# A change to a kernel

A Trainium2 kernel in raw Bass. Each change is traced through the code before it is run; then its result is given, and at the end why.

## The inputs

From the reference program:

~~~python
D_MODEL = 1024
BATCH = 1
SEQ = 1024
DEPTH = 2
DEC_BATCH = 8
DEC_SEQ = 8
PAST_LEN = 4096
PAGE_SIZE = 128
N_META = 16
W_A = D_MODEL // 4
W_B = D_MODEL // 4
W_C = D_MODEL // 2
D_MIX = W_A + W_B + W_C
H_A = 4
BW_A = W_A // H_A
CONV_W = 4
LRU_C = 8.0
HD_B = 64
H_B = W_B // HD_B
LORA_W = 32
LORA_A = 32
GN_EPS = 64e-5
H_C = 8
V_DIM = W_C // H_C
NOPE_DIM = 64
ROPE_DIM = 32
Q_RANK = D_MODEL // 4
KV_RANK = D_MODEL // 4
ROPE_THETA = 10000.0
Q_BLOCK = 128
ATTN_SCALE = (NOPE_DIM + ROPE_DIM) ** -0.5
DN_ALPHA = (2 * DEPTH) ** 0.25
DN_BETA = (8 * DEPTH) ** -0.25
_SEG = (W_A, W_A, W_B, W_B, Q_RANK, KV_RANK, ROPE_DIM, W_C)
D_IN = sum(_SEG)
SPLIT_IDX = tuple(int(i) for i in np.cumsum(_SEG)[:-1])
F32 = jnp.float32
NEG_INF = -1e30
kernel_name = 'hymba_rglru_rwkv7_mla_step'
~~~

The reference program's inputs, by name, type and shape:

~~~text
x_prompt: float32 [1, 1024, 1024]
x_sample: float32 [8, 8, 1024]
cache_ckv: float32 [2, 320, 128, 256]
cache_krope: float32 [2, 320, 128, 32]
state_conv: float32 [2, 8, 3, 256]
state_lru: float32 [2, 8, 256]
state_shift: float32 [2, 8, 256]
state_wkv: float32 [2, 8, 4, 64, 64]
page_table: int32 [8, 32]
meta_tokens: float32 [16, 1024]
w_in: float32 [2, 1024, 2080]
conv_w: float32 [2, 4, 256]
conv_b: float32 [2, 256]
lru_wr: float32 [2, 4, 64, 64]
lru_br: float32 [2, 256]
lru_wi: float32 [2, 4, 64, 64]
lru_bi: float32 [2, 256]
lru_lambda: float32 [2, 256]
rk_mix: float32 [2, 5, 256]
rk_wr: float32 [2, 256, 256]
rk_wk: float32 [2, 256, 256]
rk_wv: float32 [2, 256, 256]
rk_w0: float32 [2, 256]
rk_w1: float32 [2, 256, 32]
rk_w2: float32 [2, 32, 256]
rk_a0: float32 [2, 256]
rk_a1: float32 [2, 256, 32]
rk_a2: float32 [2, 32, 256]
rk_kk: float32 [2, 256]
rk_ka: float32 [2, 256]
rk_rk: float32 [2, 4, 64]
rk_gn_g: float32 [2, 256]
rk_gn_b: float32 [2, 256]
q_norm: float32 [2, 256]
kv_norm: float32 [2, 256]
w_uq: float32 [2, 256, 768]
w_uk: float32 [2, 256, 8, 64]
w_uv: float32 [2, 256, 8, 64]
w_out: float32 [2, 1024, 1024]
ln_g: float32 [2, 1024]
ln_b: float32 [2, 1024]
~~~

## The kernel

This version passes the check below. Parts that the changes do not touch are left out, as marked.

~~~python
from contextlib import ExitStack
import numpy as np
import concourse.bass as bass
# ... lines 4 to 9 stand in the diff
P = 128
DEPTH = 2
D = 1024
DK = D // P
N_META, SEQ = 16, 1024
TP = N_META + SEQ
NB, TS = 8, 8
NS = NB * TS
T = TP + NS
NG = 3
G = T // NG
# ... lines 21 to 27 left out
H_C, NOPE, ROPE, VD = 8, 64, 32, 64
R = 256
PAGE, N_PAGES, N_POOL = 128, 32, 320
PAST = PAGE * N_PAGES
SCALE = (NOPE + ROPE) ** -0.5
# ... lines 33 to 43 left out
RROWS = RT * P
# ... lines 45 to 48 left out
    PF[_n] = sum(w for _, w in PF.values()), _w
NPF = sum(w for _, w in PF.values())
PR = ["w0", "a0", "kk", "ka", "rk", "gn_g", "gn_b"]
C_ID, C_MD, C_ME, C_MS, C_MI, C_B32, C_ONE, C_GT, C_CAUS = range(9)
C_SQ = 9 * P
C_ROPE = C_SQ
C_ROW = C_ROPE + T
# ... lines 56 to 61 stand in the diff
    j = np.arange(P)[None, :]
    sq = [i == j,
          (i < j) & (i // 16 == j // 16),
          (i // 32 == j // 32) & (i // 16 < j // 16),
          (i < j) & (i // 32 == j // 32),
          (i <= j) & (i // 32 == j // 32),
# ... lines 68 to 72 left out
    c[:, C_CAUS * P:C_SQ] = np.where(j <= i, 0.0, NEG)
    half = ROPE // 2
    inv = np.power(np.float32(10000.0), np.float32(-2.0) * np.arange(half, dtype=np.float32) / np.float32(ROPE))
    pos = np.concatenate([np.arange(TP), np.tile(PAST + np.arange(TS), NB)]).astype(np.float32)
    ang = (pos[None, :] * inv.astype(np.float32)[:, None]).astype(np.float32).astype(np.float64)
    cos, sin = np.cos(ang), np.sin(ang)
    c[64:96, C_ROPE:C_ROPE + T] = np.concatenate([cos, cos])
    c[96:128, C_ROPE:C_ROPE + T] = np.concatenate([-sin, sin])
    row = np.arange(RROWS)
    held = (row < TP) | ((row >= RS0) & ((row - RS0) % CH < TS))
    c[:, C_ROW:C_ROW + RT] = held.reshape(RT, P).T
    t = np.arange(NS)[None, :] % TS
# ... lines 85 to 90 stand in the diff
    at, out = 0, []
    for shape in shapes:
        n = int(np.prod(shape))
        v = work[:, at:at + n]
        at += n
        if len(shape) == 2:
            v = v.rearrange("p (a b) -> p a b", a=shape[0])
        elif len(shape) == 3:
            v = v.rearrange("p (a b c) -> p a b c", a=shape[0], b=shape[1])
        elif len(shape) == 4:
            v = v.rearrange("p (a b c d) -> p a b c d", a=shape[0], b=shape[1], c=shape[2])
        out.append(v)
    assert at <= WORK, at
    return out
# ... lines 105 to 109 left out
def decoder(nc, consts, xT, x_tok, w_z, lru_w, pf, prow, lnrow, sconv, slru, sshift,
            swkv, rk_w, rk_w1, rk_w2, wuq, wuk, wukT, wuv, w_out, cache_ckv,
            cache_kr, pages_at, xres, o_ckv, o_kr, o_conv, o_lru, o_shift, o_wkv):
    ctx = ExitStack()
    with ctx:
# ... lines 115 to 119 left out
        m.wuk, m.wukT, m.wuv, m.w_out, m.cache_ckv, m.cache_kr, m.pages_at = \
            wuk, wukT, wuv, w_out, cache_ckv, cache_kr, pages_at
        m.xres, m.o_ckv, m.o_kr, m.o_conv, m.o_lru, m.o_shift, m.o_wkv = \
            xres, o_ckv, o_kr, o_conv, o_lru, o_shift, o_wkv
        def sb(name, shape, dt=F32):
            return ctx.enter_context(nc.sbuf_tensor(name, shape, dt))
        m.layer_sems = []
        def sem(name, per_layer=True):
            s = ctx.enter_context(nc.semaphore(name))
            if per_layer:
                m.layer_sems.append(s.num)
            return s
        m.sem = sem
        m.psum = ctx.enter_context(nc.psum_tensor("psum", [P, 8, 512], F32))
        m.bank = [m.psum[:, i, :] for i in range(8)]
        m.const = sb("const_sb", [P, C_N])
        m.mixed = sb("mixed", [P, DK, T])
        m.ub = sb("ub", [P, 2, 1 + RROWS])
        m.cq = sb("cq", [P, 2, T])
        m.ckv = sb("ckv", [P, 2, T])
        m.kr = sb("kr", [P, T])
        m.qlat = sb("qlat", [P, 2, H_C, NS])
# ... lines 142 to 148 stand in the diff
        with nc.Block() as block:
# ... lines 150 to 160 stand in the diff
        with nc.Fori(0, DEPTH) as layer:
            m.layer = layer
            for build in BLOCKS:
                build(nc, m)
            lo, hi = min(m.layer_sems), max(m.layer_sems)
            assert sorted(m.layer_sems) == list(range(lo, hi + 1))
# ... lines 167 to 172 left out
def project_block(nc, m):
    sem, layer, const = m.sem, m.layer, m.const
# ... lines 175 to 195 left out
    UA = CX + TP + NB * (CX + TS)
    xT, w_ring, ua, xc, r_sb, i_sb, th, lru_w, slru, lam, c8, hend, shift, shend, root = carve(
        m.work, (DK, T), (2, DK, 640), (2, UA), (2, T), (2, T), (2, T), (2, T), (2, 2, P), (2, NB), (8, 2),
        (2, 2), (2, 1 + NB), (2, NB), (2, 1 + NB), (2, G))
    sq = m.qlat[:, :, :, :].rearrange("p a b c -> p (a b c)")[:, 0:2 * G].rearrange("p (a b) -> p a b", a=2)
# ... lines 201 to 206 left out
    one = const[:, C_ONE * P:(C_ONE + 1) * P]
# ... lines 208 to 212 left out
    with nc.Block() as block:
        @block.sync
        def _(sp):
            sp.dma_start(m.pfs[:, :], m.pf[layer]).then_inc(s_par, 16)
            for i in range(4):
# ... lines 218 to 221 left out
                sp.dma_start(w_ring[:, i % 2, :, 0:hi - lo], m.w_z[layer, :, :, lo:hi]).then_inc(s_w[i], 16)
                if i == 0:
                    sp.dma_start(lru_w, m.lru_w[layer]).then_inc(s_par, 16)
                    sp.dma_start(slru, m.slru[layer]).then_inc(s_par, 16)
                    sp.dma_start(shift, m.sshift[layer]).then_inc(s_par, 16)
                    for b2 in range(2):
                        sp.dma_start(ua_s[b2][:, :, 0:CX], m.sconv[layer, :, b2]).then_inc(s_par, 16)
            sp.wait_ge(s_ze, Z_TILES.index("ub1") + 1)
            n = 0
            for b2 in range(2):
                sp.dma_start(m.o_conv[layer, :, b2, 0:1, :], ua[:, b2, TP:TP + CX]
                             .rearrange("p (o t) -> p o t", o=1)).then_inc(s_out, 16)
                sp.dma_start(m.o_conv[layer, :, b2, 1:1 + NB, :], ua_s[b2][:, :, TS:TS + CX]).then_inc(s_out, 16)
                n += 2
            sp.wait_ge(s_shift, 1)
            sp.dma_start(m.o_shift[layer], shend).then_inc(s_out, 16)
            sp.wait_ge(s_root, NG)
            sp.dma_start(m.o_ckv[layer], ckv[:, :, :]).then_inc(s_out, 16)
            sp.wait_ge(s_kr, 1)
            sp.dma_start(m.o_kr[layer], kr[64:64 + ROPE, :]).then_inc(s_out, 16)
            sp.wait_ge(s_h, 2)
            sp.dma_start(m.o_lru[layer], hend).then_inc(s_out, 16)
            sp.wait_ge(s_out, 16 * (n + 4))
        @block.gpsimd
        def _(pool):
            pool.wait_ge(s_par, N_PAR)
            for b in range(2):
                nc.gpsimd.tensor_copy(ub_h[b][:, :, 0:1], shift[:, b, :].rearrange("p (s o) -> p s o", o=1))
            for i, x in enumerate((ckv, cq)):
                pool.wait_ge(s_ze, Z_TILES.index(("ckv1", "cq1")[i]) + 1)
                for n in range(NG):
                    if i or n:
                        pool.wait_ge(s_aux, AUX_AT["norm", i] + n)
                    for b in range(2):
                        nc.gpsimd.tensor_tensor(sq[:, b, :], x[:, b, span(n)], x[:, b, span(n)],
                                                ALU.mult).then_inc(s_sq, 1)
            pool.wait_ge(s_ze, Z_TILES.index("ub1") + 1)
            for b in range(2):
                nc.gpsimd.tensor_copy(shend[:, b, 0:1], ub[:, b, TP:TP + 1])
                last = nc.gpsimd.tensor_copy(shend[:, b, 1:1 + NB].rearrange("p (s o) -> p s o", o=1),
                                             ub_s[b][:, :, TS - 1:TS])
            last.then_inc(s_shift, 1)
# ... lines 264 to 295 left out
        def _(act):
# ... lines 297 to 302 left out
            for job, i in Z_JOBS:
# ... lines 304 to 348 left out
                if job == "norm":
                    for n in range(NG):
# ... lines 351 to 354 left out
                        nc.scalar.activation(root[:, k % 2, :], aux[(AUX_AT[job, i] + n) % 2][:, 0:G], ACT.Sqrt,
                                             scale=1.0 / R, bias=const[:, C_EPS:C_EPS + 1]).then_inc(s_auxe, 1)
        @block.vector
        def _(dve):
# ... lines 359 to 365 left out
            nc.vector.tensor_scalar(lam[:, 2, :], lam[:, 1, :], 1.0, None, ALU.add).then_inc(s_c8, 1)
            dve.wait_ge(s_lam, 3)
            nc.vector.tensor_scalar(lam[:, 4, :], lam[:, 2, :], -1.0, 1e-30, ALU.add, ALU.max).then_inc(s_c8, 1)
# ... lines 369 to 375 left out
            nc.vector.tensor_tensor(lam[:, 7, :], lam[:, 5, :], lam[:, 6, :], ALU.add).then_inc(s_c8, 1)
# ... lines 377 to 395 left out
            nc.vector.tensor_tensor(kr[64:96, :], kr[64:96, :], mixed[64:96, 5, :], ALU.add).then_inc(s_kr, 1)
# ... lines 397 to 414 left out
            for b in range(2):
# ... lines 416 to 427 left out
                nc.vector.tensor_copy(hend[:, b, 1:1 + NB].rearrange("p (s o) -> p s o", o=1),
                                      smp(xc[:, b, :])[:, :, TS - 1:TS]).then_inc(s_h, 1)
# ... lines 430 to 444 left out
def rwkv_block(nc, m):
    sem, layer, const = m.sem, m.layer, m.const
# ... lines 447 to 487 left out
     akv, wt, u, o1, ob, stats, mv, on) = carve(
# ... lines 489 to 493 left out
    ident = const[:, 0:P]
# ... lines 495 to 517 left out
    with nc.Block() as block:
        @block.sync
        def _(sp):
            for dst, src in ((rkw, m.rk_w), (w1, m.rk_w1), (w2[0:LORA], m.rk_w2), (prow, m.prow), (s_in, m.swkv)):
                sp.dma_start(dst, src[layer]).then_inc(s_ld, 16)
            sp.wait_ge(s_state, RT * P // CH + 1)
            sp.dma_start(m.o_wkv[layer], s_out).then_inc(s_sto, 16)
            sp.wait_ge(s_sto, 16)
        @block.gpsimd
        def _(pool):
            chain = [0]
            def link(ins):
                chain[0] += 1
                ins.then_inc(s_pool, 1)
                pool.wait_ge(s_pool, chain[0])
            def keys(t, _):
                pool.wait_ge(s_ss, t + 1)
                nc.gpsimd.tensor_tensor(ss[:, 1, :], ss[:, 0, :], const[:, C_EPS + 1:C_EPS + 2]
                                        .to_broadcast([P, 4]), ALU.pow).then_inc(s_rn, 1)
                pool.wait_ge(s_km, t + 1)
                pool.wait_ge(s_p, t + 1)
                b = t % 2
                link(nc.gpsimd.tensor_tensor(rk, r_sb, km, ALU.mult))
                nc.gpsimd.tensor_tensor(rk, rk, prm(4), ALU.mult)
                nc.gpsimd.tensor_tensor(bh[:, b], bb, dec[:, 3], ALU.mult)
                nc.gpsimd.tensor_tensor(kh[:, b], km, dec[:, 3], ALU.mult)
                nc.gpsimd.tensor_tensor(rt, r_sb, dec[:, 0], ALU.mult).then_inc(s_pk, 1)
            def norm(t, _):
                pool.wait_ge(s_var, t + 1)
                nc.gpsimd.tensor_tensor(mv[:, :, 3], mv[:, :, 2], const[:, C_EPS + 1:C_EPS + 2]
                                        .to_broadcast([P, 4]), ALU.pow).then_inc(s_gr, 1)
            pool.wait_ge(s_ld, 16 * 5)
            run({"keys": keys, "norm": norm})
        @block.tensor
        def _(pe):
# ... lines 553 to 670 left out
            def wts(t, hf):
                pe.wait_ge(s_ev["wu"], 2 * t + hf + 1)
                nc.tensor.transpose(bank[2 + hf][:, 0:P], wu[:, hf, 0, :], ident).then_inc(s_pe["wt"], 1)
# ... lines 674 to 723 left out
        def _(act):
            bank = m.bank
            def proj(t, _):
                act.wait_ge(s_lo1, t + 1)
                nc.scalar.activation(tw[0:LORA, 0, :], bank[5][0:LORA, 0:P], ACT.Tanh)
                nc.scalar.copy(tw[0:LORA, 1, :], bank[5][0:LORA, P:2 * P]).then_inc(s_lo1e, 1)
# ... lines 730 to 735 left out
                nc.scalar.copy(v_sb[:, t % 2], bank[7][:, 0:WA]).then_inc(s_rkve, 1)
# ... lines 737 to 746 left out
            def flip(t, _):
                act.wait_ge(s_fl, t + 1)
                nc.scalar.copy(fm[:, t % 2, 0, :], bank[5]).then_inc(s_fla, 1)
# ... lines 750 to 754 left out
            def take(name, to, w=2 * P):
                def stage(t, hf):
                    act.wait_ge(s_pe[name], 2 * t + hf + 1)
                    dst = to[:, hf].rearrange("p a b -> p (a b)") if w > P else to[:, hf]
                    nc.scalar.copy(dst, bank[2 + hf][:, 0:w]).then_inc(s_ev[name], 1)
# ... lines 760 to 769 left out
        def _(dve):
# ... lines 771 to 787 left out
            def lora(t, _):
                dve.wait_ge(s_lo2, t + 1)
                nc.vector.tensor_tensor(wa, bank[5], prm(0, 2), ALU.add).then_inc(s_lo2e, 1)
# ... lines 791 to 836 left out
            def turn(t, hf):
                dve.wait_ge(s_prode, 2 * t + hf + 1)
                nc.vector.tensor_tensor(z[:, hf, 0, :].rearrange("p (a n) -> p a n", a=2), ndt[:, hf],
                                        halves(ident), ALU.add).then_inc(s_z0, 1)
            def factor(name, zi, turned, before):
                def stage(t, hf):
                    dve.wait_ge(before, 2 * t + hf + 1)
                    dve.wait_ge(s_pe[name], 2 * t + hf + 1)
                    at = 0
                    if turned is not None:
                        nc.vector.tensor_copy(turned[:, hf].rearrange("p a b -> p (a b)"), bank[2 + hf][:, 0:2 * P])
                        at = 2 * P
                    nc.vector.tensor_tensor(z[:, hf, zi + 1, :], z[:, hf, zi, :], bank[2 + hf][:, at:at + 2 * P],
                                            ALU.add).then_inc(s_ev[name], 1)
                return stage
            def wus(t, hf):
                dve.wait_ge(s_pe["wu"], 2 * t + hf + 1)
                nc.vector.tensor_tensor(wu[:, hf].rearrange("p a b -> p (a b)"), y[:, hf].rearrange("p a b -> p (a b)"),
                                        bank[2 + hf][:, 0:2 * P], ALU.add).then_inc(s_ev["wu"], 1)
            def read(t, c):
# ... lines 857 to 859 left out
                nc.vector.tensor_tensor(
                    u[rows].rearrange("p f (b j) -> p b f j", b=2),
                    m.psum[rows, 0:2, 0:P].rearrange("p b (f j) -> p b f j", f=2),
                    wu[rows, :, 1, :].rearrange("p f (b j) -> p b f j", b=2), ALU.add).then_inc(s_u, 1)
# ... lines 864 to 871 left out
            def norm(t, _):
# ... lines 873 to 881 left out
                nc.vector.tensor_scalar(mv[:, :, 2], mv[:, :, 1], GN_EPS, None, ALU.add).then_inc(s_var, 1)
# ... lines 883 to 889 left out
                nc.vector.tensor_tensor(on, ob, bonus[:, t % 2], ALU.add).then_inc(s_on, 1)
# ... lines 891 to 911 left out
def prompt_block(nc, m):
    sem, layer, const = m.sem, m.layer, m.const
# ... lines 914 to 935 left out
    wuq, wuk, wuv, wukT, val, kt, qt, pr, pT, o_sb, mx, sm, rt, rsum = carve(
        m.work, (2, H_C, P), (2, H_C * NOPE), (2, H_C * VD), (H_C, R), (RT_P, H_C * VD), (2, T), (2, T),
        (2, 9 * P), (2, 9 * P), (RT_P, H_C * VD), (2,), (4,), (2, G), (2, 4))
    ident = const[:, 0:P]
# ... lines 940 to 995 left out
    def weigh(pe, h, t):
        i = n_q * h + t
        lo, n = Q_TILES[t]
        pe.wait_ge(s_p, i + 1)
        at = group_at(h, t)
        for g in range(n_groups(t)):
            if at + g >= 2:
                pe.wait_ge(s_pte, at + g - 1)
            for c in range(4 * g, min(4 * g + 4, t + 1)):
                w = Q_TILES[c][1]
                last = nc.tensor.transpose(m.bank[4 + (at + g) % 2][0:w, (c % 4) * P:(c % 4) * P + n],
                                           pr[0:n, i % 2, c * P:c * P + w], ident[0:n, 0:n])
            last.then_inc(s_pt, 1)
        if i >= 2:
            pe.wait_ge(s_oe, i - 1)
        out = m.bank[6 + i % 2][0:n, 0:VD]
        for c in range(t + 1):
            pe.wait_ge(s_pte, at + c // 4 + 1)
            w = Q_TILES[c][1]
            last = nc.tensor.matmul(out, pT[0:w, i % 2, c * P:c * P + n], val[0:w, c, h * VD:(h + 1) * VD],
                                    start=c == 0, stop=c == t)
        last.then_inc(s_o, 1)
# ... lines 1018 to 1031 left out
    def finish(dve, link, h, t):
        i = n_q * h + t
        lo, n = Q_TILES[t]
        for g in range(n_groups(t)):
            at = group_at(h, t) + g
            dve.wait_ge(s_pt, at + 1)
# ... lines 1038 to 1054 left out
    with nc.Block() as block:
        @block.sync
        def _(sp):
            sp.dma_start(wuv, m.wuv[layer]).then_inc(s_wt, 16)
            sp.dma_start(wuk, m.wuk[layer]).then_inc(s_wt, 16)
            sp.dma_start(wuq, m.wuq[layer].rearrange("p k (h n) -> p k h n", h=H_C)).then_inc(s_wt, 16)
            sp.dma_start(wukT[0:NOPE], m.wukT[layer]).then_inc(s_wt, 16)
        @block.tensor
        def _(pe):
            pe.wait_ge(s_wt, N_W)
            for t, (lo, n) in enumerate(Q_TILES):
                if t >= 2:
                    pe.wait_ge(s_ve, t - 1)
                for k in range(2):
                    last = nc.tensor.matmul(m.bank[6 + t % 2][0:n, :], ckv[:, k, lo:lo + n], wuv[:, k, :],
                                            start=k == 0, stop=k == 1)
                last.then_inc(s_v, 1)
            pe.wait_ge(s_ve, n_q)
            for h in range(H_C):
                project(pe, h)
                scores(pe, h, 0)
                for t in range(n_q):
                    if t + 1 < n_q:
                        scores(pe, h, t + 1)
                    weigh(pe, h, t)
            for t, (lo, n) in enumerate(Q_TILES):
                pe.wait_ge(s_oe, n_q * (H_C - 1) + t + 1)
                if t >= 2:
                    pe.wait_ge(s_yte, t - 1)
                for k in range(4):
                    last = nc.tensor.transpose(m.bank[t % 2][:, k * P:k * P + n],
                                               o_sb[0:n, t, k * P:k * P + P], ident[0:n, 0:n])
                last.then_inc(s_yt, 1)
        @block.scalar
        def _(act):
            for t, (lo, n) in enumerate(Q_TILES):
                act.wait_ge(s_v, t + 1)
                nc.scalar.copy(val[0:n, t, :], m.bank[6 + t % 2][0:n, :]).then_inc(s_ve, 1)
            for h in range(H_C):
                if h % 2 == 0:
                    act.wait_ge(s_k, h // 2 + 1)
                    for j in range(2):
                        for n in range(NG):
                            last = nc.scalar.copy(kt[0:NOPE, j, span(n)], k_bank[n][j * NOPE:(j + 1) * NOPE, 0:G])
                    last.then_inc(s_ke, 1)
                act.wait_ge(s_q, h + 1)
                for n in range(NG):
                    last = nc.scalar.copy(qt[0:NOPE, h % 2, span(n)], q_bank[n][0:NOPE, 0:G])
                last.then_inc(s_qe, 1)
                act.wait_ge(s_ql, h + 1)
                nc.scalar.copy(m.qlat[:, :, h, :], m.bank[6 + n_q * h % 2][:, 0:2 * NS]
# ... lines 1106 to 1117 left out
        @block.vector
        def _(dve):
# ... lines 1120 to 1126 left out
            for h in range(H_C):
                dve.wait_ge(s_q, h + 1)
                for n in range(NG):
                    rope = const[:, C_ROPE + n * G:C_ROPE + (n + 1) * G]
                    nc.vector.tensor_tensor(qt[64:96, h % 2, span(n)], q_bank[n][64:96, 0:G], rope[64:96], ALU.mult)
                    link(nc.vector.tensor_tensor(rt[64:96, n % 2, :], q_bank[n][96:P, 0:G], rope[96:P], ALU.mult))
                    last = nc.vector.tensor_tensor(qt[64:96, h % 2, span(n)], qt[64:96, h % 2, span(n)],
                                                   rt[64:96, n % 2, :], ALU.add)
                last.then_inc(s_qd, 1)
                dve.wait_ge(s_qd, h + 1)
                nc.vector.tensor_copy(m.qr[:, h, :], qt[64:96, h % 2, TP:T])
                for t in range(n_q):
                    maxima(dve, link, h, t)
                    if t >= 1:
                        finish(dve, link, h, t - 1)
                finish(dve, link, h, n_q - 1)
            for t, (lo, n) in enumerate(Q_TILES):
                dve.wait_ge(s_yt, t + 1)
# ... lines 1145 to 1156 stand in the diff
    s_ker = sem("s_ker")
    s_sc = sem("s_sc")
    s_sce = sem("s_sce")
    s_m1 = sem("s_m1")
    s_md = sem("s_md")
    s_mb = sem("s_mb")
    s_mbe = sem("s_mbe")
    s_sub = sem("s_sub")
    s_e = sem("s_e")
    s_sum = sem("s_sum")
    s_l = sem("s_l")
    s_li = sem("s_li")
    s_ol = sem("s_ol")
    s_ole = sem("s_ole")
    s_yc = sem("s_yc")
    s_yce = sem("s_yce")
# ... lines 1173 to 1184 stand in the diff
    def q_of(b):
# ... lines 1186 to 1203 stand in the diff
        pe.wait_ge(s_kea, i + 1)
        pe.wait_ge(s_ked, i + 1)
        pe.wait_ge(s_ker, i + 1)
# ... lines 1207 to 1217 stand in the diff
        pe.wait_ge(s_sce, n)
        for k in range(2):
            nc.tensor.matmul(m.bank[6][0:TS, 0:NS], ckv[:, k, TP + b * TS:TP + (b + 1) * TS],
                             qlat[:, k, :, q_of(b)], start=k == 0, stop=False)
        nc.tensor.matmul(m.bank[6][0:TS, 0:NS], krl[0:ROPE, b * TS:(b + 1) * TS], qr[:, :, q_of(b)],
                         start=False, stop=True).then_inc(s_sc, 1)
    def turn_max(pe, b):
        pe.wait_ge(s_m1, b + 1)
        if b >= 1:
            pe.wait_ge(s_ole, b)
        nc.tensor.transpose(m.bank[7][0:NS, 0:P], m1, ident)
        for k in range(2):
            last = nc.tensor.transpose(m.bank[7][0:TS, P + k * P:P + (k + 1) * P],
                                       ckv[:, k, TP + b * TS:TP + (b + 1) * TS], ident)
        last.then_inc(s_nk, 1)
    def spread_max(pe, b):
# ... lines 1234 to 1248 stand in the diff
        i = N_G * b + g
        dve.wait_ge(s_kt, i + 1)
        if i >= 2:
            dve.wait_ge(s_sc, (N_G + 1) * ((i - 2) // N_G) + (i - 2) % N_G + 1)
        base = 3 * (i % 2)
        nc.vector.tensor_copy(ktc[:, i % 2, 4:8, :], m.bank[base + 1][:, :].rearrange("p (k n) -> p k n", k=4)) \
            .then_inc(s_ked, 1)
    def scores_out(dve, b, g):
        n = (N_G + 1) * b + g
        dve.wait_ge(s_sc, n + 1)
        if g == 0 and b >= 2:
# ... lines 1260 to 1304 stand in the diff
                if h >= 2:
                    pe.wait_ge(s_yce, h - 1)
                j = 64 * (h % 2)
                for k in range(2):
                    last = nc.tensor.matmul(m.bank[h % 2][j:j + VD, 0:NS], wuv[:, k, h * VD:(h + 1) * VD],
                                            olat[:, k, h, :], start=k == 0, stop=k == 1)
                last.then_inc(s_yc, 1)
        @block.scalar
        def _(act):
            def spread_out(b):
                act.wait_ge(s_mb, b + 1)
                nc.scalar.copy(mbc[:, b % 2, :], m.bank[7][:, 0:NS]).then_inc(s_mbe, 1)
            def probabilities(b):
                act.wait_ge(s_sub, b + 1)
                nc.scalar.activation(st[:, b % 2, :, :], st[:, b % 2, :, :], ACT.Exp, scale=SCALE).then_inc(s_e, 1)
            for i in range(N_G * NB):
                act.wait_ge(s_kt, i + 1)
                if i >= 2:
                    act.wait_ge(s_sc, (N_G + 1) * ((i - 2) // N_G) + (i - 2) % N_G + 1)
# ... lines 1324 to 1331 stand in the diff
                    probabilities(i // N_G - 1)
            spread_out(NB - 1)
            probabilities(NB - 1)
        @block.vector
        def _(dve):
            chain = [0]
# ... lines 1338 to 1343 left out
            def maxima(b):
                n = (N_G + 1) * b + N_G
                dve.wait_ge(s_sc, n + 1)
                own = st[:, b % 2, N_PAGES, :]
                link(nc.vector.tensor_copy(own, const[:, C_NEW:C_NEW + NS]))
                nc.vector.tensor_tensor(own[0:TS], m.bank[6][0:TS, 0:NS], own[0:TS], ALU.add).then_inc(s_sce, 1)
                dve.wait_ge(s_sce, n + 1)
                nc.vector.tensor_reduce(m1, by_query(st[:, b % 2]), AX, ALU.max).then_inc(s_m1, 1)
            def diagonal(b):
                dve.wait_ge(s_nk, b + 1)
                link(nc.vector.tensor_reduce(m2[0:NS, 0:1], m.bank[7][0:NS, 0:P], AX, ALU.max))
                nc.vector.tensor_scalar(mdiag[0:NS, :], ident[0:NS, 0:NS], m2[0:NS, 0:1], None,
                                        ALU.mult).then_inc(s_md, 1)
                nc.vector.tensor_copy(newk[0:TS, :], m.bank[7][0:TS, P:3 * P]).then_inc(s_nke, 1)
            def subtract(b):
                dve.wait_ge(s_mbe, b + 1)
                nc.vector.tensor_tensor(st[:, b % 2], st[:, b % 2],
                                        mbc[:, b % 2:b % 2 + 1, :].to_broadcast([P, NK, NS]),
                                        ALU.subtract).then_inc(s_sub, 1)
            def sums(b):
                dve.wait_ge(s_e, b + 1)
                nc.vector.tensor_reduce(ssum, by_query(st[:, b % 2]), AX, ALU.add).then_inc(s_sum, 1)
            def latents(b):
                dve.wait_ge(s_ol, b + 1)
                link(nc.vector.reciprocal(linv, m.bank[7][:, 2 * NS:3 * NS]))
                nc.vector.tensor_tensor(olat[:, :, :, q_of(b)], m.bank[7][:, 0:2 * NS]
                                        .rearrange("p (k h t) -> p k h t", k=2, h=H_C),
# ... lines 1371 to 1376 stand in the diff
                    i = N_G * b + g
                    if i + 1 < N_G * NB:
# ... lines 1379 to 1385 stand in the diff
            diagonal(NB - 1)
            subtract(NB - 1)
            sums(NB - 1)
            latents(NB - 1)
            for h in range(H_C):
                dve.wait_ge(s_yc, h + 1)
# ... lines 1392 to 1397 stand in the diff
    s_wo = [sem(f"s_wo{i}") for i in range(2)]
    s_ln = sem("s_ln")
    s_x = [sem(f"s_x{i}") for i in range(2)]
    s_y = sem("s_y")
    s_ye = sem("s_ye")
    s_var = sem("s_var")
# ... lines 1404 to 1410 left out
    xT, wo, lnr, xin, h, stats, mv = carve(
        m.work, (DK, T), (DK, D), (2, D), (2, D), (2, D), (2, 6), (2, 4))
    yb = [m.bank[0:2], m.bank[2:4]]
    tb = [m.bank[4:6], m.bank[6:8]]
    ident = const[:, 0:P]
    n_t = len(TOK_TILES)
    def store(sp, t):
        lo, n = TOK_TILES[t]
        sp.wait_ge(s_hn, t + 1)
        sp.dma_start(m.xres[layer + 1, lo:lo + n, :], h[0:n, t % 2, :]).then_inc(s_st[t % 2], 16)
    with nc.Block() as block:
        @block.sync
        def _(sp):
            for i in range(2):
                sp.dma_start(wo[:, :, i * 512:i * 512 + 512], m.w_out[layer, :, :, i * 512:i * 512 + 512]) \
                    .then_inc(s_wo[i], 16)
            sp.dma_start(lnr, m.lnrow[layer]).then_inc(s_ln, 16)
            for t, (lo, n) in enumerate(TOK_TILES):
                if t >= 2:
                    sp.wait_ge(s_ye, t - 1)
                sp.dma_start(xin[0:n, t % 2, :], m.xres[layer, lo:lo + n, :]).then_inc(s_x[t % 2], 16)
                if t >= 1:
                    store(sp, t - 1)
            store(sp, n_t - 1)
            sp.wait_ge(s_st[0], 16 * ((n_t + 1) // 2))
            sp.wait_ge(s_st[1], 16 * (n_t // 2))
        @block.tensor
        def _(pe):
            def transposes(t):
                lo, n = TOK_TILES[t]
                pe.wait_ge(s_hn, t + 1)
                for half in range(2):
                    if t >= 2:
                        pe.wait_ge(s_tre, 2 * (t - 2) + half + 1)
                    for k in range(4):
                        b = 4 * half + k
                        last = nc.tensor.transpose(tb[t % 2][half][:, k * P:k * P + n],
                                                   h[0:n, t % 2, b * P:b * P + P], ident[0:n, 0:n])
                    last.then_inc(s_tr, 1)
            for t, (lo, n) in enumerate(TOK_TILES):
                if t >= 2:
                    pe.wait_ge(s_ye, t - 1)
                for half in range(2):
                    pe.wait_ge(s_wo[half], 16)
                    for k in range(DK):
                        last = nc.tensor.matmul(yb[t % 2][half][0:n, :], m.mixed[:, k, lo:lo + n],
                                                wo[:, k, half * 512:half * 512 + 512], start=k == 0, stop=k == DK - 1)
                last.then_inc(s_y, 1)
                if t >= 1:
                    transposes(t - 1)
            transposes(n_t - 1)
        @block.scalar
        def _(act):
            for t, (lo, n) in enumerate(TOK_TILES):
                for half in range(2):
                    act.wait_ge(s_tr, 2 * t + half + 1)
                    nc.scalar.copy(xT[:, 4 * half:4 * half + 4, lo:lo + n],
                                   tb[t % 2][half][:, :].rearrange("p (k n) -> p k n", k=4)[:, :, 0:n]) \
                        .then_inc(s_tre, 1)
        @block.gpsimd
        def _(pool):
            for t, (lo, n) in enumerate(TOK_TILES):
                pool.wait_ge(s_var, t + 1)
                nc.gpsimd.tensor_tensor(mv[0:n, t % 2, 3:4], mv[0:n, t % 2, 2:3],
                                        const[0:n, C_EPS + 1:C_EPS + 2], ALU.pow).then_inc(s_rstd, 1)
                pool.wait_ge(s_gain, t + 1)
                nc.gpsimd.tensor_tensor(h[0:n, t % 2, :], h[0:n, t % 2, :], lnr[0:n, 1, :],
                                        ALU.add).then_inc(s_hn, 1)
        @block.vector
        def _(dve):
# ... lines 1481 to 1486 left out
            for t, (lo, n) in enumerate(TOK_TILES):
# ... lines 1488 to 1503 left out
                nc.vector.tensor_scalar(mv[0:n, b, 2:3], mv[0:n, b, 1:2], 1e-5, None, ALU.add).then_inc(s_var, 1)
# ... lines 1505 to 1509 left out
def kernel(**inputs):
# ... lines 1511 to 1515 left out
    L, f32 = DEPTH, _np.float32
    def feat(a):
        a = _np.moveaxis(a, -1, 0)
        return _np.moveaxis(a.reshape((2, P) + a.shape[1:]), 0, 1)
    def stack(f):
        return _np.ascontiguousarray(_np.stack([f(i) for i in range(L)]))
    def rows(a):
        return a.reshape(-1, P, a.shape[-1]).transpose(1, 0, 2)
    x_all = _np.concatenate([x["meta_tokens"], x["x_prompt"][0], x["x_sample"].reshape(NS, D)])
    seg = _np.cumsum([0, 256, 256, 256, 256, 256, 256, 32, 512])
    ua, ga, ub, gb, cq, ckv, kr, gc = [_np.arange(a, b) for a, b in zip(seg[:-1], seg[1:])]
    swap = _np.concatenate([_np.arange(ROPE // 2, ROPE), _np.arange(ROPE // 2)])
    cols = _np.concatenate([ua, kr, kr[swap], ckv, cq, ub, ga, gb, gc])
    head = _np.concatenate([_np.arange(NOPE + ROPE), NOPE + swap])
    qcols = _np.concatenate([h * (NOPE + ROPE) + head for h in range(H_C)])
    def lru(i):
        w = _np.zeros((P, 2, 2, P), f32)
# ... lines 1533 to 1537 left out
    def params(i):
        parts = [x["conv_w"][i].reshape(CW, 2, P).transpose(2, 0, 1).reshape(P, -1)]
        parts += [x[n][i].reshape(2, P).T for n in ("conv_b", "lru_br", "lru_bi", "lru_lambda")]
        parts += [x["rk_mix"][i].reshape(5, 2, P).transpose(2, 0, 1).reshape(P, -1)]
        parts += [x[n][i].reshape(2, P).T for n in ("q_norm", "kv_norm")]
        return _np.concatenate(parts, axis=1)
    def prow(i):
        r = _np.stack([x["rk_" + n][i].reshape(-1) for n in PR])
        return _np.broadcast_to(r, (P,) + r.shape)
    arrays = {
        "consts": constants(),
        "xT": _np.ascontiguousarray(x_all.T.reshape(DK, P, T).transpose(1, 0, 2)),
# ... lines 1550 to 1554 left out
        "lnrow": stack(lambda i: _np.broadcast_to(_np.stack([x["ln_g"][i], x["ln_b"][i]]), (P, 2, D))),
# ... lines 1556 to 1558 left out
        "swkv": stack(lambda i: x["state_wkv"][i].reshape(NB, 2, 2, HD, HD).transpose(2, 4, 0, 1, 3)
                      .reshape(P, NB, 2, HD)),
        "rk_w": stack(lambda i: _np.stack([rows(x[n][i]) for n in ("rk_wr", "rk_wk", "rk_wv")], axis=2)),
        "rk_w1": stack(lambda i: rows(_np.concatenate([x["rk_w1"][i], x["rk_a1"][i]], axis=1))),
        "rk_w2": stack(lambda i: _np.stack([x["rk_w2"][i], x["rk_a2"][i]], axis=1)),
        "wuq": stack(lambda i: rows(x["w_uq"][i][:, qcols])),
        "wuk": stack(lambda i: rows(x["w_uk"][i].reshape(R, -1))),
# ... lines 1566 to 1574 stand in the diff
        "o_lru": (L, P, 2, 1 + NB), "o_shift": (L, P, 2, 1 + NB), "o_wkv": (L, P, 1 + NB, 2, HD),
    }
    nc = _bacc.Bacc("TRN2", target_bir_lowering=False, num_devices=1)
    args = {n: nc.dram_tensor(n, a.shape, _mybir.dt.from_np(a.dtype), kind="ExternalInput").ap()
            for n, a in arrays.items()}
    for n, shape in outs.items():
        args[n] = nc.dram_tensor(n, shape, F32, kind="ExternalOutput").ap()
    decoder(nc, **args)
    r = _run(nc, [arrays], core_ids=[0]).results[0]
    y = r["xres"][L]
    ckv = r["o_ckv"].transpose(0, 3, 2, 1).reshape(L, T, R)
    krope = r["o_kr"].transpose(0, 2, 1)
    conv = r["o_conv"].transpose(0, 3, 4, 2, 1).reshape(L, 1 + NB, CW - 1, WA)
    lru_h = r["o_lru"].transpose(0, 3, 2, 1).reshape(L, 1 + NB, WA)
    shift = r["o_shift"].transpose(0, 3, 2, 1).reshape(L, 1 + NB, WA)
    wkv = r["o_wkv"].reshape(L, 2, HD, 1 + NB, 2, HD).transpose(0, 3, 4, 1, 5, 2).reshape(L, 1 + NB, H_B, HD, HD)
    def split(a):
        return a[:, None, :TP], a[:, TP:].reshape(L, NB, TS, a.shape[-1])
    p_ckv, s_ckv = split(ckv)
    p_kr, s_kr = split(krope)
    return (y[None, N_META:TP], y[TP:].reshape(NB, TS, D), p_ckv, p_kr, conv[:, :1], lru_h[:, :1], shift[:, :1],
            wkv[:, :1], s_ckv, s_kr, conv[:, 1:], lru_h[:, 1:], shift[:, 1:], wkv[:, 1:])
~~~

## The check

Each version is built for the chip and then run in the instruction-level simulator with its race detector on. The run must end, and the outputs must be finite and agree with the reference within bounds. A version can fail by a data race, a semaphore race, a deadlock, NaN or inf, wrong values, a read of memory that it has not written, or a refusal by the build. The simulator fills memory that was never written with NaN and refuses most reads of bytes that still belong to an earlier tile.

## Change 1, to the kernel above

~~~diff
--- before.py
+++ after.py
@@ -4,6 +4,7 @@
 from concourse import mybir
 F32 = mybir.dt.float32
 I32 = mybir.dt.int32
+U32 = mybir.dt.uint32
 ALU = mybir.AluOpType
 ACT = mybir.ActivationFunctionType
 AX = mybir.AxisListType.X
@@ -56,6 +57,7 @@
 C_NEW = C_ROW + RT
 C_EPS = C_NEW + NS
 C_N = C_EPS + 4
+KEYS = 4
 def constants():
     c = np.zeros((P, C_N), np.float32)
     i = np.arange(P)[:, None]
@@ -85,6 +87,7 @@
     c[:, C_NEW:C_NEW + NS] = np.where((i < TS) & (i <= t), 0.0, NEG)
     c[:, C_EPS] = 1e-6
     c[:, C_EPS + 1] = -0.5
+    c[:, C_EPS + 2] = np.arange(P) % (PAGE // KEYS)
     return c
 WORK = 31800
 def carve(work, *shapes):
@@ -142,7 +145,8 @@
         m.qr = sb("qr", [ROPE, H_C, NS])
         m.pfs = sb("pfs", [P, NPF])
         m.work = sb("work", [P, WORK])
-        m.pages = sb("pages", [1, NB * N_PAGES], I32)
+        m.pages = sb("pages", [P, NB * N_PAGES // KEYS], U32)
+        pages_in = sb("pages_in", [P, NB * N_PAGES // KEYS], I32)
         s_const = sem("s_const", False)
         s_copy = sem("s_copy", False)
         xT_sb, = carve(m.work, (DK, T))
@@ -150,11 +154,16 @@
             @block.sync
             def _(sp):
                 sp.dma_start(m.const[:, :], m.consts).then_inc(s_const, 16)
-                sp.dma_start(m.pages[:, :], m.pages_at).then_inc(s_const, 16)
+                sp.dma_start(pages_in[:, :], m.pages_at).then_inc(s_const, 16)
                 sp.dma_start(m.xres[0], m.x_tok).then_inc(s_copy, 16)
                 sp.dma_start(xT_sb, m.xT).then_inc(s_const, 16)
                 sp.wait_ge(s_const, 48)
                 sp.wait_ge(s_copy, 16)
+            @block.vector
+            def _(dve):
+                dve.wait_ge(s_const, 48)
+                nc.vector.tensor_scalar(m.pages[:, :], pages_in[:, :], float(PAGE // KEYS),
+                                        m.const[:, C_EPS + 2:C_EPS + 3], ALU.mult, ALU.add)
             @block.gpsimd
             def _(pool):
                 nc.gpsimd.memset(m.ub[:, :, :], 0.0)
@@ -1145,12 +1154,12 @@
                 y = m.mixed[:, 4:8, lo:lo + n]
                 nc.vector.tensor_tensor(y, y, m.bank[t % 2][:, :].rearrange("p (k n) -> p k n", k=4)[:, :, 0:n],
                                         ALU.mult).then_inc(s_yte, 1)
-PG = 4
+PG = KEYS
 N_G = N_PAGES // PG
 def sample_block(nc, m):
     sem, layer, const = m.sem, m.layer, m.const
     s_wv = sem("s_wv")
-    s_pg = [[sem(f"s_pg{i}{g}") for g in range(2)] for i in range(2)]
+    s_pg = [[sem(f"s_pg{i}{g}") for g in range(N_G // 2)] for i in range(2)]
     s_kt = sem("s_kt")
     s_kea = sem("s_kea")
     s_ked = sem("s_ked")
@@ -1173,12 +1182,13 @@
     s_nk = sem("s_nk")
     s_nke = sem("s_nke")
     s_krl = sem("s_krl")
+    s_qrr = sem("s_qrr")
+    s_wd = sem("s_wd")
     s_dve = sem("s_dve4")
-    KW = R + ROPE
     NK = N_PAGES + 1
-    pages, st, ktc, ktr, wuv, newk, olat, m1, mdiag, mbc, ssum, linv, m2, krl = carve(
-        m.work, (2, N_PAGES, KW), (2, NK, NS), (2, 2 * PG, P), (2, PG, P), (2, H_C * VD), (R,),
-        (2, H_C, NS), (NS,), (NS,), (2, NS), (NS,), (NS,), (2,), (NS,))
+    pgc, pgr, st, ktc, ktr, wuv, newk, olat, m1, mdiag, mbc, ssum, linv, m2, krl, qrr = carve(
+        m.work, (2, N_G, PG * R), (2, N_G, PG * ROPE), (2, NK, NS), (2, 2 * PG, P), (2, P), (2, H_C * VD), (R,),
+        (2, H_C, NS), (NS,), (NS,), (2, NS), (NS,), (NS,), (2,), (NS,), (NB, PG * NS))
     ident = const[:, 0:P]
     one = const[:, C_ONE * P:(C_ONE + 1) * P]
     qlat, qr, ckv, kr = m.qlat, m.qr, m.ckv, m.kr
@@ -1186,18 +1196,17 @@
         return slice(b * TS, (b + 1) * TS)
     def transposes(pe, b, g):
         i = N_G * b + g
-        pe.wait_ge(s_pg[b % 2][g // (N_G // 2)], 16 * PG * N_G // 2 * 2 * (b // 2 + 1))
+        pe.wait_ge(s_pg[b % 2][g // 2], 4 * 16 * (b // 2 + 1))
         if i >= 2:
             pe.wait_ge(s_kea, i - 1)
             pe.wait_ge(s_ked, i - 1)
             pe.wait_ge(s_ker, i - 1)
         base = 3 * (i % 2)
         for j in range(PG):
-            pg = PG * g + j
             for k in range(2):
                 nc.tensor.transpose(m.bank[base + j // 2][:, (2 * (j % 2) + k) * P:(2 * (j % 2) + k + 1) * P],
-                                    pages[:, b % 2, pg, k * P:(k + 1) * P], ident)
-            last = nc.tensor.transpose(m.bank[base + 2][0:ROPE, j * P:(j + 1) * P], pages[:, b % 2, pg, R:KW], ident)
+                                    pgc[:, b % 2, g, j * R + k * P:j * R + (k + 1) * P], ident)
+        last = nc.tensor.transpose(m.bank[base + 2][:, 0:P], pgr[:, b % 2, g, :], ident)
         last.then_inc(s_kt, 1)
     def scores(pe, b, g):
         i = N_G * b + g
@@ -1207,11 +1216,13 @@
         n = (N_G + 1) * b + g
         if n >= 1:
             pe.wait_ge(s_sce, n)
+        nc.tensor.matmul(m.bank[6][:, 0:PG * NS], ktr[:, i % 2, :], qrr[:, b, :], start=True, stop=False,
+                         skip_group_check=True)
         for j in range(PG):
             out = m.bank[6][:, j * NS:(j + 1) * NS]
             for k in range(2):
-                nc.tensor.matmul(out, ktc[:, i % 2, 2 * j + k, :], qlat[:, k, :, q_of(b)], start=k == 0, stop=False)
-            last = nc.tensor.matmul(out, ktr[0:ROPE, i % 2, j, :], qr[:, :, q_of(b)], start=False, stop=True)
+                last = nc.tensor.matmul(out, ktc[:, i % 2, 2 * j + k, :], qlat[:, k, :, q_of(b)], start=False,
+                                        stop=k == 1, skip_group_check=True)
         last.then_inc(s_sc, 1)
     def own_scores(pe, b):
         n = (N_G + 1) * b + N_G
@@ -1234,15 +1245,23 @@
         pe.wait_ge(s_md, b + 1)
         pe.wait_ge(s_nke, b + 1)
         nc.tensor.matmul(m.bank[7][:, 0:NS], one[0:NS, :], mdiag[0:NS, :], start=True, stop=True).then_inc(s_mb, 1)
-    def weigh(pe, b):
-        pe.wait_ge(s_mbe, b + 1)
-        pe.wait_ge(s_e, b + 1)
+    def weigh(pe, b, g):
+        if g == 0:
+            pe.wait_ge(s_mbe, b + 1)
+            pe.wait_ge(s_e, b + 1)
+        for q in (g, g + 1):
+            for j in range(PG):
+                for k in range(2):
+                    last = nc.tensor.matmul(m.bank[7][:, k * NS:(k + 1) * NS],
+                                            pgc[:, b % 2, q, j * R + k * P:j * R + (k + 1) * P],
+                                            st[:, b % 2, PG * q + j, :], start=q == 0 and j == 0 and k == 0,
+                                            stop=False, skip_group_check=True)
+            last.then_inc(s_wd, 1)
+        if g + 2 < N_G:
+            return
         for k in range(2):
-            for pg in range(N_PAGES):
-                nc.tensor.matmul(m.bank[7][:, k * NS:(k + 1) * NS], pages[:, b % 2, pg, k * P:(k + 1) * P],
-                                 st[:, b % 2, pg, :], start=pg == 0, stop=False)
             nc.tensor.matmul(m.bank[7][:, k * NS:(k + 1) * NS], newk[0:TS, k * P:(k + 1) * P],
-                             st[0:TS, b % 2, N_PAGES, :], start=False, stop=True)
+                             st[0:TS, b % 2, N_PAGES, :], start=False, stop=True, skip_group_check=True)
         pe.wait_ge(s_sum, b + 1)
         nc.tensor.matmul(m.bank[7][:, 2 * NS:3 * NS], one, ssum, start=True, stop=True).then_inc(s_ol, 1)
     def group_out(dve, b, g):
@@ -1260,45 +1279,48 @@
             dve.wait_ge(s_ol, b - 1)
         nc.vector.tensor_copy(st[:, b % 2, PG * g:PG * (g + 1), :],
                               m.bank[6][:, 0:PG * NS].rearrange("p (k n) -> p k n", k=PG)).then_inc(s_sce, 1)
-    def load(sp, b, pg, half):
-        at = sp.value_load(m.pages[0:1, bass.ds(pg + b * N_PAGES, 1)], min_val=0, max_val=N_POOL - 1)
-        row = at + layer * N_POOL
-        sp.dma_start(pages[:, b % 2, bass.ds(pg, 1), 0:R],
-                     m.cache_ckv[bass.ds(row, 1)].rearrange("o p r -> p o r")).then_inc(s_pg[b % 2][half], 16)
-        sp.dma_start(pages[:, b % 2, bass.ds(pg, 1), R:KW],
-                     m.cache_kr[bass.ds(row, 1)].rearrange("o p r -> p o r")).then_inc(s_pg[b % 2][half], 16)
     with nc.Block() as block:
         @block.sync
         def _(sp):
             sp.dma_start(wuv, m.wuv[layer]).then_inc(s_wv, 16)
+        @block.gpsimd
+        def _(pool):
             for b in range(NB):
-                if b >= 2:
-                    sp.wait_ge(s_ol, b - 1)
-                with sp.Fori(0, N_PAGES // 2) as pg:
-                    load(sp, b, pg, 0)
-                with sp.Fori(N_PAGES // 2, N_PAGES) as pg:
-                    load(sp, b, pg, 1)
+                for g in range(N_G):
+                    if b >= 2:
+                        pool.wait_ge(s_wd, N_G * (b - 2) + g + 1)
+                    n = N_G * b + g
+                    at = bass.IndirectOffsetOnAxis(m.pages[:, n:n + 1], 0)
+                    pool.indirect_dma_start(pgc[:, b % 2, g, :], None, m.cache_ckv, at).then_inc(s_pg[b % 2][g // 2], 16)
+                    pool.indirect_dma_start(pgr[:, b % 2, g, :], None, m.cache_kr, at).then_inc(s_pg[b % 2][g // 2], 16)
+            for i in range(2):
+                for g in range(N_G // 2):
+                    pool.wait_ge(s_pg[i][g], 4 * 16 * NB // 2)
+            nums = [s.num for half in s_pg for s in half]
+            pool.dma_reset(range(min(nums), max(nums) + 1))
         @block.tensor
         def _(pe):
             transposes(pe, 0, 0)
+            pe.wait_ge(s_krl, 1)
+            pe.wait_ge(s_qrr, PG + 1)
             for b in range(NB):
                 for g in range(N_G):
                     i = N_G * b + g
                     if i + 1 < N_G * NB:
                         transposes(pe, (i + 1) // N_G, (i + 1) % N_G)
-                    if g == 0:
-                        pe.wait_ge(s_krl, 1)
-                    if g == 0 and b >= 1:
-                        turn_max(pe, b - 1)
                     scores(pe, b, g)
-                    if g == 1 and b >= 1:
-                        spread_max(pe, b - 1)
-                    if g == 5 and b >= 1:
-                        weigh(pe, b - 1)
+                    if b >= 1:
+                        if g == 0:
+                            turn_max(pe, b - 1)
+                        if g == 1:
+                            spread_max(pe, b - 1)
+                        if g >= N_G // 2:
+                            weigh(pe, b - 1, 2 * g - N_G)
                 own_scores(pe, b)
             turn_max(pe, NB - 1)
             spread_max(pe, NB - 1)
-            weigh(pe, NB - 1)
+            for g in range(0, N_G, 2):
+                weigh(pe, NB - 1, g)
             pe.wait_ge(s_wv, 16)
             pe.wait_ge(s_ole, NB)
             for h in range(H_C):
@@ -1324,8 +1346,7 @@
                 base = 3 * (i % 2)
                 nc.scalar.copy(ktc[:, i % 2, 0:4, :], m.bank[base][:, :].rearrange("p (k n) -> p k n", k=4)) \
                     .then_inc(s_kea, 1)
-                nc.scalar.copy(ktr[0:ROPE, i % 2, :, :], m.bank[base + 2][0:ROPE, :]
-                               .rearrange("p (k n) -> p k n", k=4)).then_inc(s_ker, 1)
+                nc.scalar.copy(ktr[:, i % 2, :], m.bank[base + 2][:, 0:P]).then_inc(s_ker, 1)
                 if i % N_G == 2 and i >= N_G:
                     spread_out(i // N_G - 1)
                 if i % N_G == 4 and i >= N_G:
@@ -1371,6 +1392,12 @@
                                         linv.rearrange("p (o h t) -> p o h t", o=1, h=H_C)
                                         .to_broadcast([P, 2, H_C, TS]), ALU.mult).then_inc(s_ole, 1)
             nc.vector.tensor_copy(krl[0:ROPE, :], kr[64:96, TP:T]).then_inc(s_krl, 1)
+            nc.vector.memset(qrr, 0.0).then_inc(s_qrr, 1)
+            dve.wait_ge(s_qrr, 1)
+            for j in range(PG):
+                nc.vector.tensor_copy(qrr[j * ROPE:(j + 1) * ROPE, :, j * NS:(j + 1) * NS]
+                                      .rearrange("p b (h t) -> p b h t", h=H_C),
+                                      qr[:, :, :].rearrange("p h (b t) -> p b h t", b=NB)).then_inc(s_qrr, 1)
             group_out(dve, 0, 0)
             for b in range(NB):
                 for g in range(N_G):
@@ -1379,7 +1406,7 @@
                         group_out(dve, (i + 1) // N_G, (i + 1) % N_G)
                     scores_out(dve, b, g)
                     if b >= 1:
-                        step = {0: diagonal, 2: subtract, 4: sums, 6: latents}.get(g)
+                        step = {0: diagonal, 2: subtract, 4: sums, 7: latents}.get(g)
                         if step:
                             step(b - 1)
                 maxima(b)
@@ -1392,6 +1419,8 @@
                 j = 64 * (h % 2)
                 y = m.mixed[j:j + VD, 4 + h // 2, TP:T]
                 nc.vector.tensor_tensor(y, y, m.bank[h % 2][j:j + VD, 0:NS], ALU.mult).then_inc(s_yce, 1)
+            dve.wait_ge(s_pg[1][N_G // 2 - 1], 4 * 16 * NB // 2)
+            nc.vector.tensor_scalar(m.pages[:, :], m.pages[:, :], float(N_POOL * PAGE // PG), None, ALU.add)
 TOK_TILES = [(t * P, min(P, T - t * P)) for t in range(-(-T // P))]
 def output_block(nc, m):
     sem, layer, const = m.sem, m.layer, m.const
@@ -1566,9 +1595,9 @@
         "wukT": stack(lambda i: x["w_uk"][i].transpose(2, 1, 0)),
         "wuv": stack(lambda i: rows(x["w_uv"][i].reshape(R, -1))),
         "w_out": stack(lambda i: rows(x["w_out"][i])),
-        "cache_ckv": x["cache_ckv"].reshape(L * N_POOL, PAGE, R),
-        "cache_kr": x["cache_krope"].reshape(L * N_POOL, PAGE, ROPE),
-        "pages_at": x["page_table"].reshape(1, NB * N_PAGES),
+        "cache_ckv": x["cache_ckv"].reshape(L * N_POOL * PAGE // KEYS, KEYS * R),
+        "cache_kr": x["cache_krope"].reshape(L * N_POOL * PAGE // KEYS, KEYS * ROPE),
+        "pages_at": _np.ascontiguousarray(_np.repeat(x["page_table"].reshape(-1, KEYS).T, PAGE // KEYS, axis=0)),
     }
     outs = {
         "xres": (L + 1, T, D), "o_ckv": (L, P, 2, T), "o_kr": (L, ROPE, T), "o_conv": (L, P, 2, 1 + NB, CW - 1),
~~~

### Trace

1. Hunks in order.
- `U32` and `KEYS = 4`; constants column `C_EPS + 2` becomes `p % 32`.
- `m.pages` becomes [128, 64] U32; `pages_in` [128, 64] I32 is new and loaded in the opening block, where a new vector body writes `m.pages`.
- `s_pg` grows from 2x2 to 2x4; `s_qrr` and `s_wd` are new.
- The carve is changed: `pgc`, `pgr`, a smaller `ktr`, and `qrr`.
- `transposes` makes one rope transpose per group; `scores` opens bank 6 once with a 256-column matmul; `weigh` is cut into four pieces on bank 7.
- `load` on sync gives way to Pool gathers, with a closing `dma_reset`.
- PE order changes, ACT copies `ktr` whole, DVE fills `qrr`, `latents` moves from g=6 to g=7, and `m.pages` gains an offset at the end.
- The host reshapes the caches and `pages_at`.

2. Space. 16384 + 2048 + 4224 + 2048 + 256 + 1024 + 256 + 1024 = 27264 words. The small tiles add 64+64+128+64+64+2+64 = 450, and `qrr` adds 2048: 29762, under `WORK = 31800`. Outside the carve, 1024 bytes per partition become 256 + 256. Six semaphores are added; the total is in left-out lines.

3. Do the gather indices name the right rows? `reshape(-1, 4).T` is [4, 64], repeated 32 times to [128, 64]. Partition p, column n holds page 4n + p//32. The DVE forms page*32 + p%32. The cache is [20480, 1024], so that row holds positions 4s..4s+3 of the page. Column n = 8b+g covers pages 4g..4g+3 of sample b. Layer 0 reaches 319*32+31 = 10239; the final add is 320*128/4 = 10240, so layer 1 ends at 20479. All are exact in fp32. `wait_ge(s_const, 48)` is the sum of three 16s, so partial completions cannot meet it.

4. Do the keys stay matched? Slice j of both `pgc` and `pgr` is position 4s+j. The transpose of `pgr` puts rope r of slice j on partition 32j+r. `qrr` holds the rope query at partitions 32j.. and columns 64j.., with zeros elsewhere. Its columns are h*8+t, as are those of `qlat[:, k, :, q_of(b)]`. `weigh` pairs slice j with `st[..., PG*q+j, :]`, which `scores_out` filled from columns 64j. Every past key enters the sums unmasked, so reordering inside a group is harmless.

5. Who writes `qrr` before PE reads it? `memset` raises `s_qrr` to 1, `dve.wait_ge(s_qrr, 1)` orders it, and four copies raise it to 5. PE waits `PG + 1` = 5. The copies have one input and output starts 0, 32, 64, 96; source and destination views are both [32, 8, 8, 8].

6. Bank 6: does the merged group lose a partial sum? The rope matmul has `start=True` over columns 0:256, M=128, so the bits of the whole bank are cleared and then set on those columns. The eight latent matmuls have `start=False` and add. The Trainium skill's PSUM page gives exactly this clear-over-the-bank, add-where-set rule. The rewrite waits `s_sce` at n, after the previous read.

7. Bank 7: only q=0, j=0, k=0 starts. The k=1 columns have clear bits, so their first matmul overwrites, then adds. Between g=4 and g=7, is another bank 7 write placed? `turn_max` is at g=0 and `spread_max` at g=1, so no. The sum matmul clears bits only after both `newk` matmuls have finished their columns. ACT's read of `mbc` is closed by `s_mbe`, DVE's read of `newk` by `s_nke` inside `spread_max`.

8. Load counts. Each `s_pg[i][g//2]` receives two groups times two DMAs times 16 = 64 per sample. PE waits 64 at b=0, 128 at b=2, 256 at b=6; b odd is the same. All four must land, so sharing a semaphore cannot pass early. Reload of (2,0) waits `s_wd` >= 1; (3,7) waits 16; (7,7) waits 8*5+8 = 48. `weigh` raises 8 per sample, after every PE read of that `pgc` and, earlier in PE order, of `pgr`. PE matmuls complete in program order by the skill's tensor-engine page.

9. Deadlock around a change of sample? At b=1, g=7 PE runs `transposes(2, 0)` before `weigh(0, 6)`. It needs groups 0 and 1 of sample 2, hence `s_wd` >= 2, already given by `weigh(0, 0)` at g=4. `transposes(2, 1)` at b=2, g=0 uses the same count. `transposes(2, 2)` needs `s_wd` 4, given at g=5. No cycle there.

10. DVE against PE in a middle sample. At (2,0) PE runs `scores`, then `turn_max(1)`, needing `s_m1` = 2 and `s_ole` = 1; DVE gave both at the end of b=1. `diagonal(1)` follows `scores_out(2,0)`. `subtract` at g=2 needs `s_mbe`, given by ACT at i%8 = 2 after its copies. `weigh(1,0)` at g=4 needs `s_e`, given by ACT at i%8 = 4, fed by `subtract`. `latents(1)` at g=7 needs `s_ol` from `weigh(1,6)`, after `scores(2,7)`, which needs only `s_sce` of g=6 and the key copies. `st` of the other parity is rewritten at `scores_out(3,0)`, after `s_ol`. The tail, b=7, drains in order through `weigh(7, 0..6)`.

11. Is the final change of `m.pages` ordered after every gather's index read? DVE has waited `s_yc` = 8, raised by PE after it waited on all eight load semaphores at 256. Its own wait on `s_pg[1][3]` adds nothing. Closed. The next layer's gathers stand past the block's end.

12. Does `pool.dma_reset` collide with that DVE wait? Pool reaches it when all counters are 256, while PE or DVE may still have to test 256. If it clears the values, DVE would later wait for ever. The kernel keeps all layer semaphores in one contiguous range asserted for use at the loop's end, whose lines are left out, so a separate clear probably does that. The name speaks of DMA state. The Trainium skill does not say what this call does, so this stays an open risk, not a finding.

13. Gather legality: issued from GpSimd, as the DMA page requires for indirect transfers; 128 rows of 4 KiB and of 512 bytes, static U32 offsets, no cast, unique destinations. At most 16 groups, 32 DMAs, are outstanding. `skip_group_check=True` covers the interleaved starts and stops.

14. Weighing. The indices, counts, PSUM flags and wait order agree on first, middle and last trips. The riskiest new access is Pool's refill of `pgc`/`pgr`, closed by `pool.wait_ge(s_wd, N_G * (b - 2) + g + 1)`. The remaining doubt is `dma_reset` beside waits on the same semaphores. A pass is the forecast; failing that, a semaphore race.

Verdict before the run: it passes the check (chance of passing: 75 in 100).

### Result

The version passed the check.

## Why change 1 passed

A near version failed with a data race:

~~~text
PsumBankConflict: PSUM bank conflict (core 0): PE WRITE(psum) and the earlier PE WRITE(psum) both use PSUM bank 6, partitions 0-31, and nothing orders them: the earlier instruction is PE instruction #3250 and engine PE is only synchronized with PE instructions through #3238. PSUM collision: two Tensor Engine matmuls from different row tiles (stationary operands at SBUF partitions 0 and 32, tiling mode 32x128) write the same PSUM bank quadrant (partitions 0-127 and 0-127) without ordering. The PE array runs different row tiles of one tiling mode concurrently; on trn2 this is NRT error 1004 (PSUM_COLLISION) at 4 or more fp32 columns per matmul and silently wrong sums at 1-2 columns.
[cut]
~~~

From that version to this one (the hunks that bear on the fault; one other is left out):

~~~diff
--- before.py
+++ after.py
@@ -1189,5 +1189,5 @@
     pgc, pgr, st, ktc, ktr, wuv, newk, olat, m1, mdiag, mbc, ssum, linv, m2, krl, qrr = carve(
         m.work, (2, N_G, PG * R), (2, N_G, PG * ROPE), (2, NK, NS), (2, 2 * PG, P), (2, P), (2, H_C * VD), (R,),
-        (2, H_C, NS), (NS,), (NS,), (2, NS), (NS,), (NS,), (2,), (NS,), (H_C, NS))
+        (2, H_C, NS), (NS,), (NS,), (2, NS), (NS,), (NS,), (2,), (NS,), (NB, PG * NS))
     ident = const[:, 0:P]
     one = const[:, C_ONE * P:(C_ONE + 1) * P]
@@ -1217,10 +1217,11 @@
         if n >= 1:
             pe.wait_ge(s_sce, n)
+        nc.tensor.matmul(m.bank[6][:, 0:PG * NS], ktr[:, i % 2, :], qrr[:, b, :], start=True, stop=False,
+                         skip_group_check=True)
         for j in range(PG):
             out = m.bank[6][:, j * NS:(j + 1) * NS]
             for k in range(2):
-                nc.tensor.matmul(out, ktc[:, i % 2, 2 * j + k, :], qlat[:, k, :, q_of(b)], start=k == 0, stop=False)
-            last = nc.tensor.matmul(out, ktr[j * ROPE:(j + 1) * ROPE, i % 2, :],
-                                    qrr[j * ROPE:(j + 1) * ROPE, :, q_of(b)], start=False, stop=True)
+                last = nc.tensor.matmul(out, ktc[:, i % 2, 2 * j + k, :], qlat[:, k, :, q_of(b)], start=False,
+                                        stop=k == 1, skip_group_check=True)
         last.then_inc(s_sc, 1)
     def own_scores(pe, b):
@@ -1387,6 +1393,10 @@
                                         .to_broadcast([P, 2, H_C, TS]), ALU.mult).then_inc(s_ole, 1)
             nc.vector.tensor_copy(krl[0:ROPE, :], kr[64:96, TP:T]).then_inc(s_krl, 1)
+            nc.vector.memset(qrr, 0.0).then_inc(s_qrr, 1)
+            dve.wait_ge(s_qrr, 1)
             for j in range(PG):
-                nc.vector.tensor_copy(qrr[j * ROPE:(j + 1) * ROPE], qr[:, :, :]).then_inc(s_qrr, 1)
+                nc.vector.tensor_copy(qrr[j * ROPE:(j + 1) * ROPE, :, j * NS:(j + 1) * NS]
+                                      .rearrange("p b (h t) -> p b h t", h=H_C),
+                                      qr[:, :, :].rearrange("p h (b t) -> p b h t", b=NB)).then_inc(s_qrr, 1)
             group_out(dve, 0, 0)
             for b in range(NB):
~~~

The change could most easily have broken at the rope term of `scores`. `pgr` transposed whole puts the four key slices on partitions 0, 32, 64 and 96. The near version multiplied each slice alone with `ktr[j * ROPE:(j + 1) * ROPE, i % 2, :]`, a 32-row stationary operand starting at partition 32j, and every product went to bank 6. The message reports that pattern: stationary operands at SBUF partitions 0 and 32, mode 32x128, both writing bank 6 on partitions 0-127. It prints instruction numbers, not source lines, so these `ktr` matmuls are the likely pair.

The deciding rule is in the message and in the Trainium skill's PSUM page: different row tiles of one tiling mode may not write one bank quadrant at the same time, and software must keep them apart. Queue order on PE is not enough.

The passing version issues one matmul, `ktr[:, i % 2, :], qrr[:, b, :], start=True`, over all 128 partitions, so that term has no second row tile. `nc.vector.memset(qrr, 0.0)` and the four block copies make it exact: columns 64j to 64j+63 hold the query only on partitions 32j to 32j+31 and zeros elsewhere. The latent matmuls then add with `start=False`. The 32-row matmul left in bank 6, `krl[0:ROPE, ...]` in `own_scores`, starts at partition 0.

The trace in hindsight. The forecast was right. Steps 4 to 6 decided it: zero blocks in `qrr`, the count of 5 on `s_qrr`, one start in bank 6. They never tested the row-tile rule that the near version broke, so the main risk closed only by implication. Step 7 is false in "ACT's read of `mbc`" and "DVE's read of `newk`": ACT reads bank 7 and writes `mbc`, and DVE reads bank 7 and writes `newk`. The waits it names still hold. The pass ends step 12's doubt about `dma_reset` for the simulator only; its effect on a chip is not run. Step 12 rested on left-out lines and a guess about the clear, and step 2 left the semaphore total to left-out lines.

To carry over. When keys are packed so that slices start at partitions 0, 32, 64 and 96, check whether matmuls with fewer rows at different start partitions write one PSUM bank; one full-height matmul against a zero-padded block operand has a single row tile.
